# A change to a kernel

A Trainium2 kernel in raw Bass. Each change is traced through the code before it is run; then its result is given, and at the end why.

## The inputs

From the reference program:

~~~python
D_MODEL = 2048
BATCH = 1
SEQ = 128
DEPTH = 2
DEC_BATCH = 1
DEC_SEQ = 128
PAST_LEN = 128
GRID_W = 64
N_MIXERS = 2
NA_HEADS = 16
NA_HEAD_DIM = D_MODEL // NA_HEADS
NA_WIN_ROWS = 8
NA_WIN_COLS = 16
GLA_HEADS = 4
GLA_KEY_DIM = D_MODEL // 2
GLA_VAL_DIM = D_MODEL
GLA_DK = GLA_KEY_DIM // GLA_HEADS
GLA_DV = GLA_VAL_DIM // GLA_HEADS
GLA_GATE_RANK = 16
GLA_GATE_NORM = 16.0
GLA_CHUNK = 64
D_FF = 4 * D_MODEL
ROPE_THETA = 10000.0
EPS = 1e-6
ATTN_Q_BLOCK = 128
N_NA_LAYERS = (DEPTH + 1) // 2
N_GLA_LAYERS = DEPTH // 2
NEG_INF = -1e30
kernel_name = 'hybrid_natten_gla_diffusion_step'
_drawn_inputs = setup_inputs
def setup_inputs(seed: int = 0) -> dict:
    key = jax.random.key(seed)
    ks = jax.random.split(key, 24)
    nrm = lambda k, shape, s: jax.random.normal(k, shape, jnp.float32) * s
    d = D_MODEL
    return {
        'x_prompt': nrm(ks[0], (BATCH, SEQ, d), 1.0),
        'x_sample': nrm(ks[1], (DEC_BATCH, DEC_SEQ, d), 1.0),
        'cache_na_k': nrm(ks[2], (DEC_BATCH, N_NA_LAYERS, NA_HEADS, PAST_LEN, NA_HEAD_DIM), 1.0),
        'cache_na_v': nrm(ks[3], (DEC_BATCH, N_NA_LAYERS, NA_HEADS, PAST_LEN, NA_HEAD_DIM), 1.0),
        'state_gla': nrm(ks[4], (DEC_BATCH, N_GLA_LAYERS, 2, GLA_HEADS, GLA_DK, GLA_DV), 1.0),
        'c': nrm(ks[5], (DEC_BATCH, d), 1.0),
        'c_ctx': nrm(ks[6], (d,), 1.0),
        'w_ada': nrm(ks[7], (DEPTH, d, 6 * d), 0.5 * d ** -0.5),
        'b_ada': nrm(ks[8], (DEPTH, 6 * d), 0.01),
        'norm_g': 1.0 + nrm(ks[9], (DEPTH, 4, d), 0.01),
        'w_qkv_na': nrm(ks[10], (N_NA_LAYERS, d, 3 * d), d ** -0.5),
        'w_o_na': nrm(ks[11], (N_NA_LAYERS, d, d), d ** -0.5),
        'rpb_na': nrm(ks[12], (N_NA_LAYERS, NA_HEADS, 2 * NA_WIN_ROWS - 1, 2 * NA_WIN_COLS - 1), 0.1),
        'w_qkvg_gla': nrm(ks[13], (N_GLA_LAYERS, d, 2 * GLA_KEY_DIM + 2 * GLA_VAL_DIM), d ** -0.5),
        'w_a1_gla': nrm(ks[14], (N_GLA_LAYERS, 2, d, GLA_GATE_RANK), d ** -0.5),
        'w_a2_gla': nrm(ks[15], (N_GLA_LAYERS, 2, GLA_GATE_RANK, GLA_KEY_DIM), GLA_GATE_RANK ** -0.5),
        'b_a_gla': nrm(ks[16], (N_GLA_LAYERS, 2, GLA_KEY_DIM), 0.1),
        'g_head_gla': 1.0 + nrm(ks[17], (N_GLA_LAYERS, GLA_DV), 0.01),
        'w_o_gla': nrm(ks[18], (N_GLA_LAYERS, GLA_VAL_DIM, d), GLA_VAL_DIM ** -0.5),
        'w1_mlp': nrm(ks[19], (DEPTH, d, D_FF), d ** -0.5),
        'w2_mlp': nrm(ks[20], (DEPTH, D_FF, d), D_FF ** -0.5),
    }
def setup_inputs(seed=0):
    import zlib
    import numpy as np
    out = dict(_drawn_inputs(seed))
    spreads = {}
    factors = {'state_gla': 15.741,
     'norm_g': 3.66,
     'rpb_na': 4.019,
     'g_head_gla': 64.0,
     'cache_na_k': 8.0,
     'cache_na_v': 8.0}
    for name, (base, spread) in spreads.items():
        noise = np.random.default_rng([zlib.crc32(name.encode()), seed]).standard_normal(out[name].shape)
        drawn = base * np.exp(spread * noise) if base else spread * noise
        out[name] = __import__('jax').numpy.asarray(drawn.astype(out[name].dtype))
    for name, factor in factors.items():
        out[name] = (out[name] * factor).astype(out[name].dtype)
    return out
~~~

## The kernel

This version passes the check below. Parts that the changes do not touch are left out, as marked.

~~~python
import concourse.bass as bass
from concourse import mybir
from contextlib import ExitStack
import numpy as np
P = 128
D = 2048
KC = D // P
TOK = 128
T2 = 2 * TOK
FF = 4 * D
HID_GROUPS = FF // D
ADA = 6 * D
# ... lines 13 to 47 left out
    after = [s > t, s < t]
# ... lines 49 to 58 left out
def build_program(nc, x_prompt, x_sample, cache_na_k, cache_na_v, state_gla, c, c_ctx, w_ada, b_ada, norm_g,
# ... lines 60 to 70 left out
    with ctx:
# ... lines 72 to 108 left out
        YN = D // YC
# ... lines 110 to 125 left out
        psum = [ctx.enter_context(nc.psum_tensor(f"PS{i}", [P, 512], f32)) for i in range(8)]
# ... lines 127 to 152 left out
        PU = NB
        GU = PU + QU
# ... lines 155 to 158 left out
        QV = FROM0 + QUADS0
        QS = QV + 1
        QG = QS + 1
        FROM1 = QG + 1
# ... lines 163 to 167 left out
        QUAD_UNITS = [A_WO0] + [A_MLP0 + SKIP0 + GU * g + PU for g in range(QUADS0)]
        QUAD_UNITS += [A_WO1 + SKIP + QU * q for q in range(3)] + [A_MLP1 + SKIP_V, A_END - QU]
        assert A_MLP1 + SKIP_V + 2 * QU - 1 == A_END
        raw_in = [sem("raw_in0"), sem("raw_in1")]
        key_in = [sem("key_in0"), sem("key_in1")]
        hi_done = sem("hi_done")
        lo_done = sem("lo_done")
        raw_half, key_half = [sem("raw_half0"), sem("raw_half1")], [sem("key_half0"), sem("key_half1")]
        hi_half, lo_half = sem("hi_half"), sem("lo_half")
        HALF, WHOLE = UNIT // 2, M_REST + 1
        unit0_used = sem("unit0_used")
        block_done = sem("block_done")
        bank_free = sem("bank_free")
        ada_in = [sem("ada_in0"), sem("ada_in1")]
        first_in = [sem(f"first_in{v}") for v in range(4)]
        first_out = sem("first_out")
        first_used, first_copied = sem("first_used"), sem("first_copied")
        first_sel, first_mod = sem("first_sel"), sem("first_mod")
        ada0_used = sem("ada0_used")
        ada_done = sem("ada_done")
        row_ready = sem("row_ready")
        row_out = sem("row_out")
        rows_in, rows_summed, rows_turned = sem("rows_in"), sem("rows_summed"), sem("rows_turned")
        mod_done = sem("mod_done")
        square_done = sem("square_done")
        hid_hi = sem("hid_hi")
        hid_done = sem("hid_done")
        h_ready = sem("h_ready")
        squared, crossed = sem("squared"), sem("crossed")
# ... lines 197 to 204 stand in the diff
        sumsq = sem("sumsq")
        std_ready = sem("std_ready")
        x_ready = sem("x_ready")
        xn_ready = sem("xn_ready")
        mod_x = sem("mod_x")
        mod_xs = sem("mod_xs")
        hm_hi = sem("hm_hi")
        MAIN = psum[0:4]
        ROWB = psum[4]
        ROWS_TB = psum[5]
        YB = [psum[0:2], psum[6:8]]
        WIDE = [psum[0:2], psum[2:4]]
        GAIN_TB = psum[2]
        PROMPT_TB, SAMPLE_TB = [psum[4], psum[6]], [psum[5], psum[7], psum[2], psum[3]]
        BETWEEN_ROWB = psum[1]
        QUAD0_BANK = psum[3]
        GAIN_ROW = WINM[0:2 * KC, :]
        GAINY = [x[:, 0:S4].rearrange("p (b n) -> p b n", b=2) for x in (TMP, TMP, SCR, TMP)]
        XJUNK = [x[:, S4 + 4 * YC:S4 + 6 * YC].rearrange("p (b n) -> p b n", b=2) for x in (TMP, TMP, SCR)]
        YG3 = [x[:, S4 + 6 * YC:S4 + 8 * YC].rearrange("p (b n) -> p b n", b=2) for x in (TMP, TMP, SCR, TMP)]
        YJUNK = [x[:, S4:S4 + 2 * YC].rearrange("p (b n) -> p b n", b=2) for x in (TMP, TMP, SCR, TMP)]
        gain_rows = nc.dram_tensor("gain_rows", [4, 2, D], f32, kind="Internal").ap()
        EVAC_INCS = (2, 2, 3, 1)
        gain_ready, gain_turned, gain_row = sem("gain_ready"), sem("gain_turned"), sem("gain_row")
        gain_stored, gain_in, y_gained = sem("gain_stored"), [sem(f"gain_in{n}") for n in range(YN)], sem("y_gained")
        diag_ready = sem("diag_ready")
        prompt_turned, sample_turned = sem("prompt_turned"), sem("sample_turned")
        prompt_xn, sample_xn = sem("prompt_xn"), sem("sample_xn")
        PLAN_WO0, PLAN_WO, PLAN_V = ((0,), (1,), (), ()), ((0,), (1,), (), ()), ((), (), (), ())
        PLAN_MLP = ((), (), (), ())
        def out_units(g, n, a):
            return () if a is None else tuple((g * PU + (a + NB + at), g * GU + (a + SKIP0 + NB + at)) for at in PLAN_MLP[n])
        mod_rows = nc.dram_tensor("mod_rows", [2 * ADA // UC, 2, 2, 4, P], f32, kind="Internal").ap()
        FLUSHES = [(A_QKV0, 32, A_WO0, 0), (32, 40, 40 - SKIP0, FROM0), (40, 64, A_MLP0 + 3 * PU, FROM0 + 3),
                   (64, 80, A_WO1, QS + 1), (80, 88, 88 - SKIP_V, FROM1), (88, A_END, A_MLP1, FROM1 + QUADS1)]
        FLUSH_AT = {(0, 0): 0, (0, 3): 1, (1, 0): 2, (2, 0): 3, (2, 3): 4, (3, 0): 5}
        ROWS = CB[:, 512:1024]
        ROWSUM_T = CB[:, 1024:1024 + P]
        QROW, QROW_V = CB[:, 1152:1152 + UC], CB[:, 1792:1792 + UC]
        PICKS, PICKS_V = CB[:, 1408:1472], SCR[:, 2 * S4 + 3840:2 * S4 + 3904]
        QUADS_VB, QUADS_SB = psum[7], psum[4]
        XF = X[:, :, :].rearrange("p b n -> p (b n)")
        QN = QU * UC
        QACC = [XF[:, D + QN * b:D + QN * b + QN] for b in range(2)]
        QTILE = [XF[:, QN * q:QN * q + QN] for q in range(2)]
        x_park = nc.dram_tensor("x_park", [P, 2, D], f32, kind="Internal").ap()
        quad_in = [sem(f"quad_in{q}") for q in range(2)]
        quad_step, quad_summed = sem("quad_step"), sem("quad_summed")
# ... lines 253 to 260 stand in the diff
        QUAD_BEFORE = [max((p for p in range(k) if QUAD_SLOT[p] == QUAD_SLOT[k]), default=None) for k in range(KC)]
        PER_SLOT = [QUAD_SLOT.count(s) for s in range(2)]
        x_parked, x_back, pick_ready = [sem("x_parked0"), sem("x_parked1")], sem("x_back"), sem("pick_ready")
        NORM_OF = ((0, 0, 1, 2), (1, 0, 3, 5), (2, 1, 1, 2), (3, 1, 3, 5))
        def rows_stored(a):
            return a * 32 - A_QKV0 * 32
        def gained(f, b, n):
            return YG3[f][:, b, :] if n == YN - 1 else Y[:, b, YC * n:YC * n + YC]
        def norm_number(f, b, pre):
            return 4 * f + 2 * b + 1 + pre if f < 3 else 4 * f + b + 1
        def output_base(m):
            return m + 4 * NB * (HID_GROUPS - 1) + 2 * NB
        def evacuated(m0, n, b):
            return m0 * 2 + (4 + 2 * sum(EVAC_INCS[:n]) + EVAC_INCS[n] * (b + 1))
        FIRST_HEADS = 4 * FV
        ORDER = [(x, j) for j in range(NA_H // 2) for x in ("QK" if 2 * j < FIRST_HEADS else "QKV")]
        SLABS = len(ORDER)
        LAST = SLABS - 1
        TAIL = NA_H - 2
        SLAB_OF = {kind: r for r, kind in enumerate(ORDER)}
        HEAD_AT = {h + 2: h for h in range(TAIL)}
        PROBS_AT = {r + 1: h for r, h in HEAD_AT.items()}
        W = 2 * DH
        OQ = SCR[:, 0:S4].rearrange("p (h t) -> p h t", h=NA_H)
        O_HI = HIDF[:, S4:2 * S4].rearrange("p (c t) -> p c t", c=KC)
        O_LO = HIDF[:, 0:S4].rearrange("p (c t) -> p c t", c=KC)
        RING = SCR[:, 2 * S4:3 * S4]
        KR = [RING[:, 512 * j:512 * j + 512].rearrange("p (h t) -> p h t", h=2) for j in range(2)]
        VR = [RING[:, 1024 + 512 * j:1536 + 512 * j].rearrange("p (s n) -> p s n", s=2) for j in range(2)]
# ... lines 290 to 597 left out
        def gla_tensor(pe, unit, wide_unit, body, quad_rows):
# ... lines 599 to 657 left out
            def final_state(i, x):
# ... lines 659 to 663 left out
                else:
                    pe.wait_ge(quad_row, QV + 2)
# ... lines 666 to 694 left out
            def between(r):
                n = r - R_ITEM
                i, t = n // 2, n % 2
                def point(p):
                    if n == -1 and p == 1:
                        gates(0)
                    if n == -1 and p == 3:
                        quad_rows(QV, 3, QUADS_VB, PICKS_V)
# ... lines 703 to 753 left out
        def gla_scalar(act, split_hi, quad_store):
# ... lines 755 to 798 left out
            for r in range(R_QK, 3 * D // UC):
# ... lines 800 to 804 left out
                if n == 0:
                    quad_store(QV, QUAD_UNITS[QV], QUADS_VB, QROW_V)
# ... lines 807 to 820 left out
                if n == ITEMS:
# ... lines 822 to 824 left out
                    quad_store(QS, QUAD_UNITS[QS], QUADS_SB, QROW_V)
# ... lines 826 to 835 left out
        def gla_vector(dve, link, split_lo, evacuate, value_tile, scan_tile, gate_tile):
# ... lines 837 to 925 left out
            for r in range(R_QK, 3 * D // UC):
# ... lines 927 to 939 left out
                        log_gates(n + 1)
                    mask(n)
                    if t:
                        scan_tile(2 * n + 1)
                        save(n - 1)
                if n == ITEMS:
                    save(n - 1)
                if r == R_G + 3:
                    dve.wait_ge(sem("gla_ostd"), 1)
                    link(nc.vector.reciprocal(ORS, ORS))
                    dve.wait_ge(sem("ghead_in"), 16)
                    fold(0)
                    fold(1)
                if r == R_G + 4:
                    fold(2)
                    fold(3)
                for g in SILU.get(r, ()):
                    multiply(g)
                for x in range(GATES_FROM.get(r - R_G, 0)):
                    gate_tile(sum(GATES_FROM.get(q, 0) for q in range(r - R_G)) + x)
                if r == R_G + 7:
                    out_lo(0)
                    out_lo(1)
                if r < R_G and r % 2:
                    evacuate_keys((r - R_QK) // 2)
                if 0 <= n < ITEMS and not t:
                    scan_tile(2 * n + 1)
                if R_G <= r < R_G + GATES_WIDE and r % 2:
# ... lines 968 to 973 stand in the diff
        def gla_pool(pool, value_quad, quad_load, set_picks):
            tt = nc.gpsimd.tensor_tensor
            linked = [0]
            def link(ins):
                linked[0] += 1
                ins.then_inc(sem("pool_own"), 1)
                pool.wait_ge(sem("pool_own"), linked[0])
            pool.wait_ge(hid_done, HID_GROUPS * KC + 2)
            pool.wait_ge(quad_out, QV * (16 * QU) + 16)
            pool.dma_start(CB[:, 0:768], t_gla).then_inc(sem("gla_in"), 16)
            link(nc.gpsimd.memset(CB[0:64, 768:768 + KEY], 0.0))
            for d in range(2):
                pool.dma_start(W2A[32 * d:32 * d + RANK, :], w_a2_gla[0, d]).then_inc(sem("gla_in"), 16)
                pool.dma_start(W2A[32 * d + RANK:32 * d + RANK + 1, :], b_a_gla[0, d:d + 1]).then_inc(
                    sem("gla_in"), 16)
            pool.wait_ge(x_ready, 16)
            link(nc.gpsimd.memset(A1, 0.0))
            for d in range(2):
                pool.dma_start(A1[:, :, 32 * d:32 * d + RANK],
                               w_a1_gla[0, d].rearrange("(c p) r -> p c r", p=P)).then_inc(sem("a1_in"), 16)
            for d in range(2):
                for rows in range(2):
                    end = nc.gpsimd.memset(LOWR[32 * rows:32 * rows + 32, d, :], 1.0 if rows == d else 0.0)
            end.then_inc(sem("low_rank_ones"), 1)
            pool.wait_ge(sem("low_rank_ones"), 1)
            value_quad()
            pool.wait_ge(pick_ready, 2 * 3)
            pool.wait_ge(ada_done, A_WO1 + 1)
# ... lines 1002 to 1005 left out
            def rotate(i):
                pool.wait_ge(bank_free, slab_evacuated(R_QK + 2 * i + 1))
                for x in range(2):
                    pairs = QKB[i % 2][:, x, 1, :].rearrange("p (h x n) -> p h x n", h=2, x=2)
                    x1, x2 = pairs[:, :, 0, :], pairs[:, :, 1, :]
                    tt(ROT[0], x2, SIN, ALU.mult)
                    link(tt(ROT[1], x1, SIN, ALU.mult))
                    tt(x1, x1, COS, ALU.mult)
                    link(tt(x2, x2, COS, ALU.mult))
                    tt(x1, x1, ROT[0], ALU.subtract)
                    link(tt(x2, x2, ROT[1], ALU.add))
                pool.sem_inc(sem("rotated"), 1)
            load_states(0)
            pool.wait_ge(sem("gla_in"), 5 * 16)
            quad_load(QS, 0)
            quad_load(QS, 1)
            rotate(0)
            for i in range(GLA_H):
                for x in range(4):
                    pool.wait_ge(sem("gla_fcopied"), 4 * i + x + 1)
                    pool.dma_start(new_gla[0, 0, x // 2, i, P * (x % 2):P * (x % 2) + P, :], FINAL[x % 2]).then_inc(
                        gla_final_out[x % 2], 16)
                    for k in ((4 * i + 2, 4 * i + 3), (), (4 * i + 4,), (4 * i + 5,))[x]:
                        if k < KC:
                            quad_load(QS, k)
                if i + 1 < GLA_H:
                    rotate(i + 1)
                    pool.wait_ge(sem("gla_o"), 2 * i + 2)
                    load_states(i + 1)
            pool.wait_ge(sem("gla_qk_turned"), ITEMS)
# ... lines 1036 to 1042 stand in the diff
        def _(sp):
            def load_slab(m, w, row, col, after=1):
                for u in range(2):
                    src = w[ds(row + u * UNIT_ROWS, UNIT_ROWS), ds(col, UC)].rearrange("(c p) n -> p c n", p=P)
                    dst = RAW[:, u, :].rearrange("p (c n) -> p c n", c=UKC)
                    sp.wait_ge(lo_half if after == 1 else lo_done, (m - after) * 2 + u + 3)
                    sp.dma_start(dst[:, 0:UKC // 2, :], src[:, 0:UKC // 2, :]).then_inc(raw_half[u], 16)
                    sp.wait_ge(lo_done, (m - after) * 2 + u + 3)
                    sp.dma_start(dst[:, UKC // 2:UKC, :], src[:, UKC // 2:UKC, :]).then_inc(raw_in[u], 16)
            def load_ada(a, layer, col, halves=range(2)):
                for u in halves:
                    sp.wait_ge(ada0_used if u == 0 else ada_done, a + 1)
                    src = w_ada[layer, u * UNIT_ROWS:(u + 1) * UNIT_ROWS, ds(col, UC)] \
                        .rearrange("(c p) n -> p c n", p=P)
                    sp.dma_start(ADW[:, u, :].rearrange("p (c n) -> p c n", c=UKC), src).then_inc(ada_in[u], 16)
            def stream(m, bodies, w, row, ada, a=0, layer=0, a_first=0):
                with sp.Fori(0, bodies) as i:
                    for s in range(2):
                        load_slab(i * 2 + (m + s), w, row, i * (2 * UC) + s * UC)
                        if s < ada:
                            load_ada(i * ada + (a + s), layer, i * (ada * UC) + (a + s - a_first) * UC)
            def load_out(m0, n, w, row, ada=None, col=0, early=False):
                for x in range(4):
                    src = w[ds(row + x * YC, YC), col + YC * n:col + YC * n + YC].rearrange("(c p) n -> p c n", p=P)
                    dst = RAW[:, x % 2, :].rearrange("p (c n) -> p c n", c=4)
                    sp.wait_ge(lo_half, m0 * 2 + (4 * n + x + 1))
                    sp.dma_start(dst[:, 0:2, :], src[:, 0:2, :]).then_inc(raw_half[x % 2], 16)
                    sp.wait_ge(lo_done, m0 * 2 + (4 * n + x + 1))
                    sp.dma_start(dst[:, 2:4, :], src[:, 2:4, :]).then_inc(raw_in[x % 2], 16)
# ... lines 1072 to 1131 left out
            def mlp_group(g, layer, m, a, at, more=False):
# ... lines 1133 to 1140 left out
                for n in range(YN):
                    plan = with_between(PLAN_MLP, n) if more else PLAN_MLP[n]
# ... lines 1143 to 1179 left out
        def _(pe):
# ... lines 1181 to 1428 left out
                    if v == 0:
                        first_select(t - 1)
                    if t > 1 and (t % 2, v) in FIRST_UNITS and (t, v) != (7, 2):
                        first_unit(FV * (t // 2 - 1) + FIRST_UNITS[t % 2, v])
            first_select(7)
            for q in range(FV * 3 - 1, FV * 4):
                first_unit(q)
            last_outputs = attention_tensor(pe, unit, features_out(HM), tokens_out(HM), ada_rows)
            def na_between(n, x):
                if n == 0 and x == 0:
                    last_outputs()
                planned_ada(A_WO0, PLAN_WO0)(n, x)
                if n == 0 and x == 1:
                    pe.wait_ge(bank_free, M_WO0 * 2 + 4)
                    quad_rows(0, 1, QUAD0_BANK)
            for n in range(YN):
                out_slab(M_WO0, n, (O_HI, O_LO), filled(1), na_between, 0)
            turn_rest(1, M_WO0)
            def mlp(layer, m, a, f, first, groups, quads=None):
                with pe.Fori(first, groups) as g:
                    mlp_group(g, layer, m, a, f, None, quads)
            def mlp_group(g, layer, m, a, f, norm=None, quads=None):
                with pe.Fori(0, NB) as i:
                    for s in range(2):
                        slab = g * (4 * NB) + i * 2 + (m + s)
                        ada = g * PU + i + a if s == 1 and a is not None else None
                        step(slab, s, features_out(HM), ada, filled(f), modulated(2 * layer + 1))
                def between(n, x):
# ... lines 1457 to 1463 stand in the diff
                    out_slab(g * (4 * NB) + (m + 2 * NB), n, FULL(HID),
                             lambda x: pe.wait_ge(hid_done, g * KC + (layer * HID_GROUPS * KC + 4 * (x + 1) + 2)),
                             between, norm)
            mlp(0, M_MLP0, A_MLP0, 2, 0, HID_GROUPS - 1, FROM0)
            mlp_group(HID_GROUPS - 1, 0, M_MLP0, A_MLP0, 2, 1, FROM0)
            pe.wait_ge(quad_row, QV + 1)
            turn_rest(2, output_base(M_MLP0))
            def value_ada(n, x):
                if n == 0 and x == 0:
                    modulated(2)()
                planned_ada(A_QKV1, PLAN_V)(n, x)
                if n == 0 and x == 2:
                    gla_low_rank_tensor(pe)
            for n in range(YN):
                out_slab(M_QKV1, n, FULL(HM), filled(3), value_ada, None, WIDE)
            turn_out = gla_tensor(pe, unit, out_unit, tokens_out(HM), quad_rows)
            def output_ada(n, x):
                if n == 0 and x == 0:
                    turn_out(3)
                if n == 0 and x == 1:
                    pe.wait_ge(h_ready, 4 * 4 + 3)
# ... lines 1485 to 1491 stand in the diff
            turn_rest(3, M_WO1)
            mlp(1, M_MLP1, None, 5, 0, QUADS1, FROM1)
            mlp(1, M_MLP1, None, 5, QUADS1, HID_GROUPS - 1)
            mlp_group(HID_GROUPS - 1, 1, M_MLP1, None, 5, 3)
        @block.scalar
        def _(act):
            actv = nc.scalar.activation
            def split_hi_whole(m, s, u):
                act.wait_ge(raw_in[u], m * 16 + 16)
                if u == 0:
                    act.wait_ge(unit0_used, m + 1)
                else:
                    act.wait_ge(block_done, m * 2 + 2)
                actv(WHI[:, 2 * s + u, :], RAW[:, u, :], ACT.Copy).then_inc(hi_done, 1)
            def split_hi(m, s, units=range(2), keys=0):
                for u in units:
                    act.wait_ge(raw_half[u], m * 16 + 16)
                    if keys:
                        act.wait_ge(key_half[u], keys * 16)
                    if u == 0:
                        act.wait_ge(unit0_used, m + 1)
                    else:
                        act.wait_ge(block_done, m * 2 + 2)
                    actv(WHI[:, 2 * s + u, 0:HALF], RAW[:, u, 0:HALF], ACT.Copy).then_inc(hi_half, 1)
                    act.wait_ge(raw_in[u], m * 16 + 16)
                    if keys:
                        act.wait_ge(key_in[u], keys * 16)
                    actv(WHI[:, 2 * s + u, HALF:UNIT], RAW[:, u, HALF:UNIT], ACT.Copy).then_inc(hi_done, 1)
# ... lines 1520 to 1529 left out
            def quad_store(q, unit, bank=ROWS_TB, row=QROW):
                act.wait_ge(quad_summed, q + 2)
                act.wait_ge(quad_out, q * (16 * QU) + 16)
                actv(row, bank[:, 0:UC], ACT.Copy).then_inc(quad_row, 1)
                act.wait_ge(quad_row, q + 2)
                for j in range(QU):
                    act.dma_start(mod_rows[ds(unit + j, 1)].rearrange("o h b j n -> (o b j) h n"),
                                  row[32 * j:32 * j + 8, :].rearrange("p (h n) -> p h n", h=2)).then_inc(quad_out, 16)
            def fetch_rows(i):
                first, end, stored, quads = FLUSHES[i]
                act.wait_ge(row_out, rows_stored(stored))
                if quads:
                    act.wait_ge(quad_out, quads * (16 * QU) + 16)
# ... lines 1543 to 1573 left out
                    src = gained(f, b, n)
                    act.wait_ge(y_gained, 8 * f + 2 * n + b + 1)
                actv(junk[:, at % 2, :], src, ACT.Square, accum_out=ACC[:, row, b, n:n + 1]).then_inc(squared, 1)
            def out_squares(m0, f, n):
                for b in range(2):
                    act.wait_ge(bank_free, evacuated(m0, n, b))
                    square("y", f, n, b)
            def more_squares(f, parts):
                if f is not None and f < 3:
                    for x, n in parts:
                        for b in range(2):
                            square(x, f, int(n), b)
            def last_squares(m0, f, b):
                act.wait_ge(bank_free, evacuated(m0, YN - 1, b))
                square("y", f, YN - 1, b)
                if f < 3:
                    square("g", f, YN - 1, b)
            def out_slab(m0, n, ada=(), f=None, last=False, keys=0, early=False):
                m = m0 + 2 * n
                if n == 0 and f is not None:
                    fetch_rows(FLUSH_AT[f, 0])
                split_hi(m + 1, 1)
                if n and (f, n) in FLUSH_AT:
                    fetch_rows(FLUSH_AT[f, n])
                if f is not None and n:
                    out_squares(m0, f, n - 1)
                for a, at in ada if early else ():
                    ada_row(a)
                    store_row(a, at)
                if n == 0 and f == 0:
                    quad_store(0, QUAD_UNITS[0], QUAD0_BANK)
                if n == YN - 2 and f == 2:
                    quad_store(QG, QUAD_UNITS[QG], QUAD0_BANK)
# ... lines 1607 to 1613 stand in the diff
                for a, at in () if early else ada:
                    ada_row(a)
# ... lines 1616 to 1622 stand in the diff
                    for b in range(2):
                        square("x", -1, n, b)
                norm_std(0, STD, SUMS[:, XX, :])
            def norm_std(r, std, sums):
                act.wait_ge(sumsq, r + 1)
                actv(std, sums, ACT.Sqrt, bias=EPSC[:, :], scale=1.0 / D).then_inc(std_ready, 1)
            def stream_stds(f, b):
                norm_std(norm_number(f, b, 0), STD[:, b:b + 1], SUMS[:, YY, b:b + 1])
                if f < 3:
                    norm_std(norm_number(f, b, 1), STD[:, b:b + 1], XSUM[:, b:b + 1])
            def modulate(f, shift, g):
                act.wait_ge(prompt_turned, 4 * f + g + 1)
                bank = PROMPT_TB[g % 2]
                for k in range(4 * g, 4 * g + 4):
                    at = P * (k % 4)
                    end = actv(SQ[:, k, 0:TOK], bank[:, at:at + P], ACT.Identity, bias=MODT[:, shift + k, 0:1],
                               scale=GAIN[:, k, 0:1])
                end.then_inc(mod_x, 1)
            def finish_stage(m0, f, layer=0, j=0):
                actv(GS[:, 22 + f:23 + f], EPSC[:, :], ACT.Sqrt)
                last_squares(m0, f, 0)
                stream_stds(f, 0)
                if f < 3:
                    split_hi(m0 + 2 * YN, 0)
                    shift = ADA_BLOCKS * layer + KC * j
                    act.wait_ge(sem("pre_gain"), f + 1)
                    modulate(f + 1, shift, 0)
                    modulate(f + 1, shift, 1)
# ... lines 1651 to 1720 left out
            def mlp(layer, m, a, quads, units):
                mlp_group(0, layer, m, a)
                with act.Fori(1, HID_GROUPS - 1) as g:
                    mlp_group(g, layer, m, a, (g + (quads - 1), g * units + (QUAD_UNITS[quads] - units)))
                mlp_group(HID_GROUPS - 1, layer, m, a, (QV - 2, QUAD_UNITS[QV - 2]) if layer == 0 else None, True,
                          layer == 1)
            def mlp_group(g, layer, m, a, quad=None, complete=False, last=False):
# ... lines 1728 to 1732 left out
                if quad is not None:
                    quad_store(*quad)
# ... lines 1735 to 1743 left out
            gla_scalar(act, split_hi, quad_store)
# ... lines 1745 to 1749 left out
        def _(dve):
# ... lines 1751 to 1828 left out
                end.then_inc(quad_step, 1)
            def out_tiles(q):
                if isinstance(q, int) and q in (QV - 1, QG):
                    return GATE_TILES if q == QG else LAST_TILES
                return OUT_TILES
            def quad_out_tile(q, n, x):
                if q is not None:
                    k = KC - sum(out_tiles(q)[n:]) + x
                    quad_tile(q, k, QUAD_SLOT[k], QUAD_SLOT[:k].count(QUAD_SLOT[k]))
            def value_tile(k):
                quad_tile(QV, k, QUAD_SLOT[k], QUAD_SLOT[:k].count(QUAD_SLOT[k]))
            def scan_tile(k):
                quad_tile(QS, k, QUAD_SLOT[k], QUAD_SLOT[:k].count(QUAD_SLOT[k]))
            def gate_tile(k):
                quad_tile(QG, k, QUAD_SLOT[k], QUAD_SLOT[:k].count(QUAD_SLOT[k]))
            def value_slab(n):
                m = M_QKV1 + 2 * n
                for part in range(4):
                    split_lo(m + 1 + part // 2, 1 - part // 2, (part % 2,))
                    k = 4 * n + part - 2
                    if k == 0:
                        dve.wait_ge(x_parked[1], 16 * 2)
                    if k >= 0:
                        value_tile(k)
                for b in range(2):
                    evacuate_out(m, n, b, False, VG, WIDE, b + 7)
            def out_slab(m0, n, add, f=None, last=False, quad=None):
                m = m0 + 2 * n
# ... lines 1857 to 1864 stand in the diff
                if flush is not None and n < YN - 1:
                    sum_rows(flush)
                if f is not None:
                    if n >= 2:
                        for x in (range(2) if n == 2 else (2,)):
                            for b in range(2):
                                gain_y(f, x, b)
                    if n == 3 and f < 3:
                        for x in range(3):
                            if x == 1 and flush is not None:
                                sum_rows(flush)
                            for b in range(2):
                                cross(f, x, b)
# ... lines 1878 to 1889 stand in the diff
                bank, y = banks[n % 2][b][:, :], dst[:, b, YC * n:YC * n + YC]
                dve.wait_ge(block_done, m * 2 + ends)
                if add:
                    end = tt(y, bank, y, ALU.add)
                else:
                    end = ts(y, bank, 1.0, None, ALU.mult)
                end.then_inc(bank_free, EVAC_INCS[n])
            def rstd(r, dst, std=STD):
                dve.wait_ge(std_ready, r + 1)
                link(nc.vector.reciprocal(dst, std))
            def diag(b):
                ts(DIAG[:, b, :], IDENT, XR[:, b:b + 1], None, ALU.mult).then_inc(diag_ready, 1)
            def gain(layer, norm, mod, plus):
                first = ADA_BLOCKS * layer + KC * mod
                ng = NGT[:, (4 * layer + norm) * KC:(4 * layer + norm + 1) * KC]
                link(ts(GAIN[:, :, :], MODT[:, first:first + KC, :], plus, None, ALU.add))
                link(tt(GAIN[:, :, :], GAIN[:, :, :],
                        ng.unsqueeze(2).broadcast_to([P, KC, 2]), ALU.mult))
            def gain_post(f, layer, norm, mod):
                gain(layer, norm, mod, 0.0)
                dve.sem_inc(gain_ready, 1)
            def residual(f, n, b):
                dve.wait_ge(y_gained, 8 * f + 2 * n + b + 1)
                if f == 3:
                    dve.wait_ge(x_back, 80)
                x = X[:, b, YC * n:YC * n + YC]
                nc.vector.scalar_tensor_tensor(x, gained(f, b, n), YR[:, b:b + 1], x, ALU.mult, ALU.add).then_inc(
                    x_ready, 1)
# ... lines 1918 to 1942 left out
            def both_norms(f, m0, add, layer, norm, mod):
                flush = FLUSH_AT.get((f, YN - 1))
                stream_norm(m0, f, 0, add)
                if flush is not None:
                    add_biases(flush)
                gain(layer, norm, mod, 1.0)
# ... lines 1949 to 2049 left out
            def mlp(layer, m):
                quads, first = ((QUADS0, FROM0), (QUADS1, FROM1))[layer]
                dve.wait_ge(x_parked[1], 16 * (2 * layer + 1))
                mlp_group(0, layer, m, False, first, False)
                with dve.Fori(1, min(quads, HID_GROUPS - 1)) as g:
                    mlp_group(g, layer, m, False, g + first)
                if quads < HID_GROUPS - 1:
                    with dve.Fori(quads, HID_GROUPS - 1) as g:
                        mlp_group(g, layer, m)
                mlp_group(HID_GROUPS - 1, layer, m, True, HID_GROUPS - 1 + first if quads == HID_GROUPS else None)
            def mlp_group(g, layer, m, complete=False, quad=None, add=True):
                if quad is None:
                    with dve.Fori(0, NB) as i:
                        hidden_body(g, i, layer, m)
                elif complete:
                    hidden_body(g, 0, layer, m, quad, (0, 1), 1)
                    with dve.Fori(1, NB) as i:
                        hidden_body(g, i, layer, m, quad, (0, 1), 1)
                    quad_tile(quad, LAST_UP - 1, (LAST_UP - 1) % 2, NB)
                else:
                    hidden_body(g, 0, layer, m, quad, (1,))
                    with dve.Fori(1, NB - 1) as i:
                        hidden_body(g, i, layer, m, quad, (0, 1))
                    hidden_body(g, NB - 1, layer, m, quad, (0,))
                for n in range(YN):
                    out_slab(g * (4 * NB) + (m + 2 * NB), n, add, 2 * layer + 1 if complete else None,
                             complete and layer and n == YN - 1, quad=quad)
            def hidden_body(g, i, layer, m, quad=None, tiles=(), ahead=0):
                for s in range(2):
# ... lines 2079 to 2082 left out
                    if s in tiles:
                        quad_tile(quad, i * 2 + (s - 1 + ahead), (1 + s + ahead) % 2, i + ((s + 1 + ahead) // 2 - 1))
# ... lines 2085 to 2102 left out
            gla_vector(dve, link, split_lo, evacuate, value_tile, scan_tile, gate_tile)
            for n in range(YN):
                out_slab(M_WO1, n, False, 2, False, QG)
# ... lines 2106 to 2114 left out
        def _(pool):
# ... lines 2116 to 2142 left out
            def load_gain(f, parts=range(YN)):
                if 0 in parts:
                    pool.wait_ge(gain_row, f + 1)
                    pool.dma_start(gain_rows[f].rearrange("b (k n) -> k b n", k=KC), GAIN_ROW).then_inc(gain_stored, 16)
                    pool.wait_ge(gain_stored, 16 * (f + 1))
                m0 = (M_WO0, output_base(M_MLP0), M_WO1, output_base(M_MLP1))[f]
                for n in parts:
                    if n >= 2:
                        pool.wait_ge(lo_done, m0 * 2 + (2 * 4 + 2 * (n - 2) + 1 + 3))
                    cols = slice(YC * n, YC * n + YC)
                    for b in range(2):
                        pool.dma_start(GAINY[f][:, b, cols], gain_rows[f, b:b + 1, cols].partition_broadcast(P)).then_inc(
                            gain_in[n], 16)
            def quad_load(q, k):
# ... lines 2157 to 2161 left out
                unit, end, edge = QUAD_UNITS[q], QUAD_UNITS[q] + QU, ADA // UC
# ... lines 2163 to 2166 left out
                    pool.dma_start(QTILE[slot][:, at:at + n],
                                   w_ada[first // edge, P * k:P * k + P, col:col + n]).then_inc(quad_in[slot], 16)
            def park_x(times, h, picks=PICKS):
                for b in range(2):
                    pool.wait_ge(x_ready, 8 * times - 4 * (1 - b))
                    pool.dma_start(x_park[:, b], X[:, b, :]).then_inc(x_parked[b], 16)
                if picks is not None:
                    set_picks(times + 1, picks)
                pool.wait_ge(x_parked[0], 16 * times)
                pool.wait_ge(h_ready, 4 * h)
            def return_x(quads):
                pool.wait_ge(quad_summed, quads + 1)
                pool.dma_start(X[:, :, :], x_park).then_inc(x_back, 16)
            def set_picks(times, picks):
                nc.gpsimd.memset(picks, 0.0).then_inc(pick_ready, 1)
                pool.wait_ge(pick_ready, 2 * times - 1)
                nc.gpsimd.memset(picks[:, 0:1], 1.0)
                nc.gpsimd.memset(picks[:, 36:37], 1.0).then_inc(pick_ready, 1)
            pool.wait_ge(h_ready, 4)
            attention_pool(pool, quad_load)
            pool.wait_ge(h_ready, 4 * 2)
            set_picks(1, PICKS)
            pool.wait_ge(quad_summed, 2)
            for b, x in enumerate((x_prompt, x_sample)):
                if b:
                    pool.wait_ge(lo_done, M_WO0 * 2 + (3 + 3))
                pool.dma_start(X[:, b, :], x[0]).then_inc(x_back, 16)
            load_gain(0)
# ... lines 2195 to 2203 stand in the diff
                park_x(2, 4, PICKS_V)
                for k in range(KC):
                    quad_load(QV, k)
            gla_pool(pool, value_quad, quad_load, set_picks)
            pool.wait_ge(h_ready, 4 * 5)
# ... lines 2209 to 2215 stand in the diff
            park_x(3, 6, None)
            for q in range(FROM1, FROM1 + QUADS1):
                for k in range(KC):
                    quad_load(q, k)
            return_x(FROM1 + QUADS1)
            load_gain(3)
            pool.wait_ge(newk_out, 16 * (NA_H // 2))
            for j in range(2):
                pool.wait_ge(newv_out[j], 16)
_INS = ['x_prompt', 'x_sample', 'cache_na_k', 'cache_na_v', 'state_gla', 'c', 'c_ctx', 'w_ada', 'b_ada', 'norm_g',
        'w_qkv_na', 'w_o_na', 'rpb_na', 'w_qkvg_gla', 'w_a1_gla', 'w_a2_gla', 'b_a_gla', 'g_head_gla', 'w_o_gla',
        'w1_mlp', 'w2_mlp']
_OUTS = [(1, TOK, D), (1, TOK, D), (1, 1, NA_H, TOK, DH), (1, 1, NA_H, TOK, DH), (1, 1, 2, GLA_H, DK, DV)]
def kernel(**inputs):
    import numpy as _np
    import concourse.bacc as _bacc
    from concourse import mybir as _mybir
    from concourse.bass_utils import run_bass_kernel_spmd as _run
    nc = _bacc.Bacc("TRN2", target_bir_lowering=False, num_devices=1)
    arrays, args = {}, []
    named = [(n, _np.ascontiguousarray(inputs[n])) for n in _INS]
    named += list(zip(("t_base", "t_window", "t_gla"), shape_tables()))
    for name, a in named:
        arrays[f"in_{name}"] = a
        args.append(nc.dram_tensor(f"in_{name}", a.shape, _mybir.dt.from_np(a.dtype), kind="ExternalInput").ap())
    for i, shape in enumerate(_OUTS):
        args.append(nc.dram_tensor(f"out_{i}", shape, _mybir.dt.float32, kind="ExternalOutput").ap())
    build_program(nc, *args)
    r = _run(nc, [arrays], core_ids=[0])
    return tuple(r.results[0][f"out_{i}"] for i in range(len(_OUTS)))
~~~

## The check

Each version is built for the chip and then run in the instruction-level simulator with its race detector on. The run must end, and the outputs must be finite and agree with the reference within bounds. A version can fail by a data race, a semaphore race, a deadlock, NaN or inf, wrong values, a read of memory that it has not written, or a refusal by the build. The simulator fills memory that was never written with NaN and refuses most reads of bytes that still belong to an earlier tile.

## Change 1, to the kernel above

~~~diff
--- before.py
+++ after.py
@@ -197,8 +197,10 @@
         SQUARES = [("x", -1, n, b) for n in range(4) for b in range(2)]
         for f in range(4):
             parts = ("y0", "x0", "y1", "x1", "y2", "x2", "g0", "g1", "x3", "g2")
-            if f in (1, 2):
+            if f == 1:
                 parts = ("y0", "y1", "x0", "x1", "y2", "x2", "g0", "g1", "x3", "g2")
+            if f == 2:
+                parts = ("y0", "y1", "y2", "x0", "x1", "x2", "g0", "g1", "x3", "g2")
             SQUARES += [(x, f, int(n), b) for x, n in parts for b in range(2) if x == "y" or f < 3]
             SQUARES += [(x, f, 3, b) for b in range(2) for x in "yg" if x == "y" or f < 3]
         SQUARED = {key: number + 1 for number, key in enumerate(SQUARES)}
@@ -253,8 +255,8 @@
         quad_row, quad_out = sem("quad_row"), sem("quad_out")
         OUT_TILES = (3, 3, 3, 1)
         UP_TILES = KC - sum(OUT_TILES)
-        GATES_FROM = {3: 1, 4: 1, 5: 1, 6: 2, 7: 2}
-        LAST_TILES, GATE_TILES = (4, 3, 0, 0), (3, 4, 2, 0)
+        GATES_FROM = {3: 1, 4: 1, 5: 1}
+        LAST_TILES, GATE_TILES = (4, 3, 0, 0), (4, 4, 3, 0)
         LAST_UP = KC - sum(LAST_TILES)
         assert LAST_UP == 2 * NB + 1
         QUAD_SLOT = [k % 2 for k in range(KC)]
@@ -968,6 +970,8 @@
                     evacuate_gates((r - R_G) // 2)
                 if r >= R_G + GATES_WIDE:
                     evacuate(M_QKV1 + r, r % 2, to(r))
+            for k in range(3, 5):
+                gate_tile(k)
             multiply(7)
             out_lo(2)
             out_lo(3)
@@ -1036,7 +1040,7 @@
             pool.wait_ge(sem("gla_kend"), GLA_H)
             pool.dma_start(GHEAD, g_head_gla[0:1, :].partition_broadcast(P)).then_inc(sem("ghead_in"), 16)
             set_picks(4, PICKS)
-            for k in range(KC - 2):
+            for k in range(KC - 4):
                 quad_load(QG, k)
         block = ctx.enter_context(nc.Block())
         @block.sync
@@ -1457,7 +1461,7 @@
                     planned_ada(None if a is None else g * PU + (a + NB), PLAN_MLP)(n, x)
                     if quads is not None and norm is None and n == YN - 1 and x == 3:
                         quad_rows(g + quads, 2 * layer + 2)
-                    if quads is not None and norm is not None and n == 1 and x == 3:
+                    if quads is not None and norm is not None and n == 2 and x == 0:
                         pe.wait_ge(mod_done, 3)
                         quad_rows(g + quads, 2 * layer + 2)
                 for n in range(YN):
@@ -1485,7 +1489,7 @@
                     ada_rows(A_WO1)
                 if n:
                     planned_ada(A_WO1, PLAN_WO)(n, x)
-                if n == 2 and x == 2:
+                if n == 2 and x == 3:
                     quad_rows(QG, 4, QUAD0_BANK)
             for n in range(YN):
                 out_slab(M_WO1, n, FULL(HM), filled(4), output_ada, 2)
@@ -1607,7 +1611,7 @@
                 if n == YN - 2 and f == 1:
                     quad_store(QV - 1, QUAD_UNITS[QV - 1])
                 if f is not None and n == YN - 1:
-                    more_squares(f, ("x2", "g0", "g1", "x3", "g2"))
+                    more_squares(f, (("x0", "x1") if f == 2 else ()) + ("x2", "g0", "g1", "x3", "g2"))
                     return
                 if not last:
                     split_hi(m + 2, 0, range(2), keys)
@@ -1616,7 +1620,7 @@
                     store_row(a, at)
                 if 0 < n < YN - 1 and f not in (1, 2):
                     more_squares(f, (("x0",), ("x1",))[n - 1])
-                if n == YN - 2 and f in (1, 2):
+                if n == YN - 2 and f == 1:
                     more_squares(f, ("x0", "x1"))
             def start_squares():
                 for n in range(YN):
@@ -1857,8 +1861,6 @@
                 split_lo(m + 1, 1)
                 if quad is not None and out_tiles(quad)[n]:
                     quad_out_tile(quad, n, 0)
-                    if n == 2 and f == 2:
-                        quad_out_tile(quad, n, 1)
                 flush = FLUSH_AT.get((f, n))
                 if n == 1 and f is not None:
                     store_gain(f)
@@ -1878,12 +1880,15 @@
                     if n == YN - 1:
                         return
                 split_lo(m + 2, 0)
-                if quad is not None:
-                    for x in range(1 if n < 2 or f != 2 else 2, out_tiles(quad)[n]):
-                        quad_out_tile(quad, n, x)
+                more = range(1, out_tiles(quad)[n]) if quad is not None else ()
+                behind = 2 if flush is not None and f is not None else YN + 1
+                for x in more[:behind - 1]:
+                    quad_out_tile(quad, n, x)
                 if flush is not None:
                     add_biases(flush)
                     gain_post(*NORM_OF[f])
+                for x in more[behind - 1:]:
+                    quad_out_tile(quad, n, x)
                 for b in range(2):
                     evacuate_out(m, n, b, add, Y, YB, b + 7)
             def evacuate_out(m, n, b, add, dst, banks, ends):
@@ -2195,9 +2200,8 @@
             park_x(1, 3)
             for q in range(FROM0, QV):
                 for k in range(KC):
-                    if q == QV - 1 and k == KC - 1:
-                        load_gain(1, (0, 1))
                     quad_load(q, k)
+            load_gain(1, (0, 1))
             return_x(QV)
             load_gain(1, (2, 3))
             def value_quad():
@@ -2209,7 +2213,7 @@
             for b in range(2):
                 pool.wait_ge(gla_final_out[b], 16 * 2 * GLA_H)
             load_gain(2, (0, 1))
-            for k in range(KC - 2, KC):
+            for k in range(KC - 4, KC):
                 quad_load(QG, k)
             return_x(FROM1)
             load_gain(2, (2, 3))
~~~

### Trace

1. Hunks, in diff order.
 - SQUARES: for f=2, y2 moves ahead of x0 and x1. This table numbers `squared`.
 - Constants: GATES_FROM drops from 7 tiles to 3, and GATE_TILES goes from (3,4,2,0) to (4,4,3,0).
 - `gla_vector`: two `gate_tile` calls, k=3 and 4, after the slab loop.
 - `gla_pool`: QG loads cover k=0..11, formerly 0..13.
 - PE `mlp_group`: the last `quad_rows` of a complete group moves from (n=1,x=3) to (n=2,x=0).
 - PE `output_ada`: `quad_rows(QG, 4, QUAD0_BANK)` moves from (2,2) to (2,3), bank psum[3].
 - ACT `out_slab`, two hunks: for f=2 the x0/x1 squares move from n=2 to n=3.
 - DVE `out_slab`, first hunk: the special second tile at n=2, f=2 is removed from the part before `split_lo(m + 2, 0)`.
 - DVE `out_slab`, second hunk: tiles 1.. all come after `split_lo(m + 2, 0)`; where a flush exists, tiles from the third on come after `gain_post`.
 - Pool: `load_gain(1, (0, 1))` moves behind the last quad load of QV-1, and QG loads 12..15 come after `load_gain(2, (0, 1))`.

2. Squares, f=2. Does ACT's issue order still match the numbering? At n=1 `out_squares` gives y0, and at n=2 it gives y1. At n=3 it gives y2, then `more_squares` gives x0,x1,x2,g0,g1,x3,g2. `last_squares` then gives y3 and g3 for each b. The table is y0,y1,y2,x0,x1,x2,g0,g1,x3,g2, then (y,g) of 3 per b. They are equal. For f=1 the table and both ACT branches keep their old content. The order is consistent.

3. Tile count for QG. In the loop r=R_G+3, +4, +5 give k=0,1,2, and the new lines give 3 and 4. In `quad_out_tile`, `k = KC - sum(out_tiles(q)[n:]) + x`:
 - n=0: 16-11=5, giving 5..8.
 - n=1: 16-7=9, giving 9..12.
 - n=2: 16-3=13, giving 13..15.
 - n=3: nothing.

 All 16 tiles appear once, in order, and slot use stays in sequence.

4. Range slicing. For f=2, n=0: `FLUSH_AT[(2,0)]` = 3, so `behind` is 2 and `more` is range(1,4). The slice `more[:1]` is {1} and `more[1:]` is {2,3}. Without a flush `behind` is 5, so `more[:4]` is everything and `more[4:]` is empty. With `quad` None, `more` is an empty tuple. No tile is lost or doubled.

5. Pool against DVE for QG. Pool loads up to 11 and then enters `load_gain(2, (0, 1))`, which waits `gain_row` ≥ 3. DVE at n=1 runs tile 9 (x=0) and then `store_gain`. That needs loads up to 9 only. Loading tile 11 into its slot needs tile 9 at most, if slots alternate as `QUAD_SLOT = [k % 2 ...]` starts out. Tile 12 is the last tile of n=1, behind `store_gain` on DVE, so its load behind `gain_row` does not circle back. The gain row itself follows `gain_post` at n=0, which stands behind tiles 5 and 6, both already loaded. No cycle here.

6. Pool against DVE for QV-1. LAST_TILES (4,3,0,0) gives tiles 9..12 at n=0 and 13..15 at n=1. All 16 loads now precede `load_gain(1, (0, 1))`. They depend on tiles up to 13 or so, and tile 13 is x=0 of n=1. The gain row is needed by `gain_y` only at n=2. This closes.

7. PE `quad_rows` for QV-1 at (2,0). ACT at n=2, f=1 runs `split_hi(m + 1, 1)` and then `quad_store(QV - 1, ...)`, which waits `quad_summed`. Does ACT hold back anything PE needs to reach (2,0)? The first half of slab n=2 was split by `split_hi(m + 2, 0)` in n=1. Tiles 14 and 15 on DVE follow n=1's `split_lo(m + 2, 0)`, whose hi half ACT issues in n=1, before this store. The wait on `mod_done` 3 concerns `add_biases` work that DVE issues at n=0 or earlier in the visible order. No cycle is visible.

8. The same question for QG at n=2, f=2. ACT order in `out_slab` n=2:
 - `split_hi(m + 1, 1)`
 - `out_squares(m0, f, n - 1)`
 - `if n == YN - 2 and f == 2: quad_store(QG, QUAD_UNITS[QG], QUAD0_BANK)`
 - then, further down, `split_hi(m + 2, 0, range(2), keys)`

 The store begins with `act.wait_ge(quad_summed, q + 2)`, here QG+2. ACT cannot issue slab n=3's first hi halves until this wait is met.

9. What meets `quad_summed` ≥ QG+2? The body of `quad_rows` is left out, but visible uses fix its meaning. ACT copies `bank[:, 0:UC]` after it, so PE's column sums of QG must be in psum[3]. Pool's `return_x` waits `quad_summed` ≥ quads+1 before it overwrites X, where QACC lies. So the sum must come after the accumulator holds all 16 tiles, tile 15 included. PE issues it at (2,3), now one x later.

10. Where does DVE issue tile 15? At n=2 `more` is range(1,3). `quad_out_tile(quad, 2, 0)` is k=13, before the flush and gain work. The removed lines `if n == 2 and f == 2: quad_out_tile(quad, n, 1)` put the second tile there too, which with the old count of 2 made every tile precede `split_lo(m + 2, 0)`. Now `split_lo(m + 2, 0)` comes first, and k=14 and 15 follow it. DVE is a strict FIFO queue by the Trainium skill's TensorE page, so tile 15 cannot overtake a blocked split.

11. Does `split_lo(m + 2, 0)` depend on ACT's `split_hi(m + 2, 0)`? Its body is left out. Its result is the low remainder of RAW after the high part in WHI, which ACT writes with `.then_inc(hi_half, 1)` and `.then_inc(hi_done, 1)`. The visible loader confirms the dependence. SP's `load_out` waits only `lo_half` or `lo_done` before writing over RAW, which ACT's Copy also reads. So a `lo_done` step must imply that ACT's high split of that unit is finished. Hence the low split of slab n=3's first units waits on hi increments that ACT has not issued.

12. Can those hi increments come from elsewhere? `hi_half` and `hi_done` are ACT's alone in the printed code, and the counts are cumulative per unit. ACT's earlier increments stop at `split_hi(m + 1, 1)`, one half-slab short. No other engine supplies them.

13. The ring at n=2 is closed:
 - ACT waits for `quad_summed` QG+2.
 - PE's `quad_rows(QG, ...)` waits for tile 15.
 - DVE's tile 15 stands behind `split_lo(m + 2, 0)`.
 - That split waits for ACT's `split_hi(m + 2, 0)`, which stands behind ACT's wait.

 Could Pool or slot timing avoid it? No: the ring consists of program order and counts, so it holds on every schedule. If `quad_rows` did not wait for tile 15, PE would read unfinished sums, but the passing code needs that order and nothing in the diff alters it.

14. Remaining place: `gate_tile(3)` and `gate_tile(4)` after the GLA loop. Their loads come after `gla_kend`, `ghead_in` and `set_picks(4, PICKS)`, all ahead of the QG loads exactly as for tiles 0..2. This closes as far as printed.

15. Weighing: the square numbering, tile counts, Pool order and the f=1 path close. The QG path at n=2 does not. A third tile at n=2 and the loss of the early second tile put the last sums behind a split that ACT withholds until those sums are stored. The run is forecast to stop there, with ACT, PE and DVE waiting on each other, before any wrong value can be seen.

Verdict before the run: it deadlocks (chance of passing: 4 in 100).

### Result

The version deadlocked.

~~~text
DeadlockException: Deadlock detected!
simulate(): machine quiescent with 9 timeline(s) still parked — deadlock:
  Core 0: DVE waits for ACT, ACT waits for PE, PE waits for DVE.
  The program has branches, so an instruction said to be still to come may never run.
  Core 0: DVE is stuck at I-16957 (TensorTensor, kernel.py:1776): hi_half (Sem110) is 256 and must be >= 257. ACT I-12938 (Activation, kernel.py:1519) would add 1, but comes 7 instructions after I-12929, where ACT is stuck; 63 more instructions would add to it.
  Core 0: ACT is stuck at I-12929 (EventSemaphore, just before kernel.py:1537): quad_summed (Sem164) is 8 and must be >= 9. PE I-8565 (Matmult, kernel.py:1263) would add 1, but comes 8 instructions after I-8557, where PE is stuck; 1 more instruction would add to it.
  Core 0: PE is stuck at I-8557 (EventSemaphore, just before kernel.py:1263): quad_step (Sem163) is 127 and must be >= 129. DVE I-16967 (TensorScalarPtr, kernel.py:1832) would add 1, but comes 6 instructions after I-16957, where DVE is stuck; 29 more instructions would add to it.
  Core 0: PL is stuck at I-19186 (DMACopy, kernel.py:2184): quad_summed (Sem164) is 8 and must be >= 9. PE I-8565 (Matmult, kernel.py:1263) would add 1, but comes 8 instructions after I-8557, where PE is stuck; 1 more instruction would add to it.
  Core 0: SP is stuck at I-1433 (
~~~

## Trying a fix

Step 13 found this ring: DVE has `hi_half` 256 of 257, ACT `quad_summed` 8 of 9, PE `quad_step` 127 of 129. The QG store must stop withholding `split_hi(m + 2, 0)`; moving it behind that split keeps DVE's new tile order. The cut SP line is not needed.

~~~diff
--- before.py
+++ after.py
@@ -1607,6 +1607,4 @@
                 if n == 0 and f == 0:
                     quad_store(0, QUAD_UNITS[0], QUAD0_BANK)
-                if n == YN - 2 and f == 2:
-                    quad_store(QG, QUAD_UNITS[QG], QUAD0_BANK)
                 if n == YN - 2 and f == 1:
                     quad_store(QV - 1, QUAD_UNITS[QV - 1])
@@ -1621,4 +1619,6 @@
                 if 0 < n < YN - 1 and f not in (1, 2):
                     more_squares(f, (("x0",), ("x1",))[n - 1])
+                if n == YN - 2 and f == 2:
+                    quad_store(QG, QUAD_UNITS[QG], QUAD0_BANK)
                 if n == YN - 2 and f == 1:
                     more_squares(f, ("x0", "x1"))
~~~

The split now needs its loads into RAW and slots that PE likely frees by x=1 of n=2, before the sum at (2,3); DVE then reaches tiles 14 and 15 and the store follows. The new risk is psum[3] being rewritten before the later copy, but the copy still precedes the n=3 `split_hi(m + 1, 1)` that PE needs. `fetch_rows` at n=3 still follows the store. A fault hidden behind the deadlock remains possible. Chance of passing: 87 in 100.

The patched version passed the check.

The run confirms that the ring is gone and that the outputs agree; the patched version was not run on a chip. The patch cures the fault. It gives up the early QG store, which now waits for the next slab's first high halves. Issuing tiles 14 and 15 before `split_lo(m + 2, 0)` would also break the ring, but take back part of the change; no run tried it. When PE frees the slots was a guess at left-out lines.

## Why change 1 failed

The deciding rule is a wait cycle through program order, and it comes from the code. The same store order stood in the kernel before the change: there n=2 had two QG tiles, and the removed `if n == 2 and f == 2:` call put the second before the split, where the first already stood. A chip would hang too: the Trainium skill's TensorE page gives ACT and DVE strict FIFO queues.

The trace in hindsight. Steps 8 to 13 decided it and hold, step 10 above all.

Steps 9 and 11 rested on left-out bodies, and the message bears out both dependences.

Step 7's guess at what `mod_done` covers also rests on left-out lines. The patched version keeps the f=1 path, the Pool order and the square numbering that steps 2, 5, 6 and 7 closed, so those doubts are settled as far as the simulator goes, though no run tested those hunks alone.

To carry over. When work on one engine is moved behind a wait for another engine's increment, check whether that other engine waits, before that increment in its own program, for the result of the moved work. Follow it through every engine between, here DVE tile, PE sum, ACT store, ACT split.
